# A change to a kernel

A Trainium2 kernel in Tile. Each change is traced through the code before it is run; then its result is given, and at the end why.

## The inputs

From the reference program:

~~~python
D_MODEL = 1024
BATCH = 1
SEQ = 512
DEPTH = 2
SSM_GROUP = 16
N_GROUPS = D_MODEL // SSM_GROUP
SSM_STATE = 64
N_HEADS = 16
HEAD_DIM = D_MODEL // N_HEADS
ATTN_DIM = N_HEADS * HEAD_DIM
D_FF = 4 * D_MODEL
Q_BLOCK = 128
N_A_LAYERS = DEPTH // 2
N_B_LAYERS = DEPTH - N_A_LAYERS
RMS_EPS = 1e-6
DT_MIN = 1e-3
DT_MAX = 1e-1
DEPTH_2 = 1
MEM_LEN = 256
DIFF_HEADS = 8
DIFF_HEAD_DIM = 64
DIFF_V_DIM = 2 * DIFF_HEAD_DIM
DIFF_QK_WIDTH = DIFF_HEADS * 2 * DIFF_HEAD_DIM
DIFF_WIDTH = DIFF_HEADS * DIFF_V_DIM
CONV_WIDTH = D_MODEL
CONV_K = 3
MEM_HEADS = 4
MEM_HEAD_DIM = 256
MEM_WIDTH = MEM_HEADS * MEM_HEAD_DIM
N_BRANCH = 3
D_FF_2 = 4 * D_MODEL
NORM_EPS = 1e-6
MASK_VALUE = -1e30
SPLIT_SIZES = (DIFF_QK_WIDTH, DIFF_QK_WIDTH, DIFF_WIDTH, 3 * CONV_WIDTH, MEM_WIDTH, N_BRANCH * D_MODEL)
SPLIT_POINTS = tuple(int(v) for v in np.cumsum(SPLIT_SIZES)[:-1])
PROJ_WIDTH = int(sum(SPLIT_SIZES))
_drawn_inputs = setup_inputs
def setup_inputs(seed=0):
    out = dict(first_inputs(seed))
    for name, value in second_inputs(seed + 1).items():
        if name != "x":
            out[name + "_2"] = value
    return out
def setup_inputs(seed=0):
    import zlib
    import numpy as np
    out = dict(_drawn_inputs(seed))
    spreads = {}
    factors = {'ssm_a_re': 64.0,
     'norm_mem_g_2': 8.0,
     'q_norm_g_2': 6.577,
     'k_norm_g_2': 6.163,
     'lam_k1_2': 2.997,
     'lam_q2_2': 24.141,
     'lam_k2_2': 64.0,
     'subln_g_2': 11.855,
     'mq_norm_g_2': 8.0,
     'mk_norm_g_2': 8.0,
     'norm_mlp_g_2': 3.802}
    for name, (base, spread) in spreads.items():
        noise = np.random.default_rng([zlib.crc32(name.encode()), seed]).standard_normal(out[name].shape)
        drawn = base * np.exp(spread * noise) if base else spread * noise
        out[name] = __import__('jax').numpy.asarray(drawn.astype(out[name].dtype))
    for name, factor in factors.items():
        out[name] = (out[name] * factor).astype(out[name].dtype)
    return out
~~~

## The kernel

This version passes the check below. Parts that the changes do not touch are left out, as marked.

~~~python
import math
from contextlib import ExitStack
import numpy as np
import concourse.bass as bass
import concourse.tile as tile
from concourse import mybir
F32 = mybir.dt.float32
F32R = mybir.dt.float32r
I32 = mybir.dt.int32
AF = mybir.ActivationFunctionType
ALU = mybir.AluOpType
AX = mybir.AxisListType
P = 128
S = 512
D = 1024
M = 256
EPS = 1e-6
NEG = -1e30
MAGIC = 12582912.0
LAM_INIT = 0.8 - 0.6 * math.exp(-0.3 * 0)
AHEAD = 2
UBUFS = 10
SQ = (0, 1, 2, 3)
WH = (3, 5, 7)
WO = (4, 6, 8)
NT = (1, 2, 3, 5, 7)
NF = (1, 2, 5)
NM = (2, 3, 4)
PAIR = "pair"
FG = 2
EA = ("a11", "s1", "a12")
SW = ("woo",)
N0 = (-16, -11, -10, -9, -8, -7, -6, -6, -4, -4, -3, -1)
N1 = (-10, -7, -6, -5, -4, -4, -3, -3, -2, -2, -1, 0)
LEAD = (N0, N1)
WB = 16
ME = ("PE", "Activation")
TB = 75 - WB
WE = {"1": 1, "2": 0, "3": 1, "4": 1, "a11": 0, "s1": 0, "a12": 0, "s2": 0, "a22": 0, "s4": 0, "s3": 0}
PAIRED = (0, 4, 1, 5, 2, 6, 3, 7)
EM = 0
VX = (0, 0)
DF = (1,)
WL = (1, 1)
FILL = (9, 0, 2, 0, 1, 1, 0, 0, 2, 3, 0, 1, 1, 0, 1, 1, 0, 0, 0, 0, 2, 0, 1, 1, 0, 0, 0, 0, 0, 1, 0, 0, 2, 0, 1, 1, 0, 0, 1, 0, 0, 0, 0, 0, 6, 0, 2, 2, 0, 2, 6, 5, 1, 3)
MULT, ADD, SUB, MAX, MIN = ALU.mult, ALU.add, ALU.subtract, ALU.max, ALU.min
C_MSK, C_SH, C_SF, C_LT, C_HM, C_END = 0, 128, 176, 224, 230, 246
GAINS = ("mlp0", "mlp1", "kv", "mix1", "fin", "mix2", "mlp2", "mem")
G_OFF = {n: 8 * i for i, n in enumerate(GAINS)}
O_QN, O_KN, O_SUB, O_MQ, O_MK, O_BG, O_CW, O_BF, O_END = 64, 65, 66, 67, 69, 71, 95, 119, 120
def const_pack():
    c = np.zeros((P, C_END), np.float32)
    r = np.arange(P)
    c[:, C_MSK:C_MSK + 128] = np.where(r[None, :] > r[:, None], NEG, 0.0)
    for h in range(2):
        c[64 * h:64 * h + 64, C_SH + 16 + h] = 1.0
    c[:, C_SF + 16] = 1.0
    k = (r % 64) // 16
    c[:, C_LT + 0] = k == 2
    c[:, C_LT + 1] = k == 3
    c[:, C_LT + 2] = k < 2
    c[:, C_LT + 3] = -1.0 * (k == 0)
    c[:, C_LT + 4] = -1.0 * (k == 1)
    c[:, C_LT + 5] = k > 1
    for h in range(16):
        c[:, C_HM + h] = r % 16 == h
    return c
def bc_pack():
    b = np.zeros((64, 2, 8, 128), np.float32)
    for m in range(8):
        for o in (0, 32):
            b[o + 2 * m, 0, m, 0:64] = 1.0
            b[o + 2 * m + 1, 0, m, 64:128] = 1.0
            b[o + m, 1, m, :] = 1.0
    return b
def layout(**a):
    o = {}
    f = lambda k: np.asarray(a[k])
    c = np.ascontiguousarray
    o["cst"] = const_pack()
    o["idb"] = np.concatenate([np.eye(P), np.kron(np.eye(8), np.ones((16, 16)))], axis=1).astype(np.float32)
    o["bcs"] = bc_pack()
    x = f("x")[0]
    o["xT"] = c(x.T.reshape(8, P, S).transpose(1, 0, 2))
    o["xU"] = c(x.reshape(64, 8, 64, 16)[:, ::-1].transpose(1, 3, 2, 0).reshape(P, 64, 64))
    o["memT"] = c(f("mem_2")[0].T.reshape(8, P, M).transpose(1, 0, 2))
    def pair(v):
        return v.reshape((32, 2, 64) + v.shape[2:]).transpose(
            (1, 2, 0) + tuple(range(3, 1 + v.ndim))).reshape((P, 32) + v.shape[2:])
    pa = np.empty((P, 3, 32), np.float32)
    pa[:, 0] = pair(np.broadcast_to(f("ssm_log_dt")[0][:, None], (64, 64)))
    pa[:, 1] = pair(f("ssm_a_re")[0])
    pa[:, 2] = pair(f("ssm_a_im")[0])
    o["spA"] = pa
    o["spB"] = np.stack([pair(f("ssm_b_re")[0]), pair(f("ssm_b_im")[0])], axis=1)
    o["spC"] = np.stack([pair(f("ssm_c_re")[0].transpose(0, 2, 1)),
                         pair(f("ssm_c_im")[0].transpose(0, 2, 1))], axis=1)
    gd = np.zeros((P, 2, 64), np.float32)
    gd[:16, 0] = f("mix_norm")[0].reshape(64, 16).T
    gd[:16, 1] = f("ssm_d")[0].reshape(64, 16).T
    o["gd"] = gd
    gb = f("mix_norm")[0].reshape(32, 2, 16).transpose(1, 0, 2)
    o["gB"] = c(np.repeat(gb, 64, axis=0))
    col = lambda v: v.reshape(-1, P).T
    pc = np.zeros((P, O_END), np.float32)
    for n, v in zip(GAINS, (f("mlp_norm")[0], f("mlp_norm")[1], f("kv_norm"), f("mix_norm")[1], f("final_norm"),
                            f("norm_mix_g_2")[0], f("norm_mlp_g_2")[0], f("norm_mem_g_2")[0])):
        pc[:, G_OFF[n]:G_OFF[n] + 8] = col(v)
    pc[:, O_QN] = np.tile(f("q_norm_g_2")[0], 2)
    pc[:, O_KN] = np.tile(f("k_norm_g_2")[0], 2)
    pc[:, O_SUB] = f("subln_g_2")[0]
    pc[:, O_MQ:O_MQ + 2] = col(f("mq_norm_g_2")[0])
    pc[:, O_MK:O_MK + 2] = col(f("mk_norm_g_2")[0])
    pc[:, O_BG:O_BG + 24] = col(f("b_gate_2")[0])
    for i in range(3):
        pc[:, O_CW + 8 * i:O_CW + 8 * i + 8] = col(f("conv_w_2")[0][i])
    pc[:, O_BF] = np.tile(f("b_f"), 8)
# ... lines 118 to 120 left out
    def stat(w):
        kk, n = w.shape
        return c(w.reshape(kk // D, 8, P, n // P, P).transpose(3, 0, 2, 1, 4))
    def mov(w):
        return c(w.reshape(4, 2, P, 2, S).transpose(3, 0, 2, 1, 4))
    wg = f("ssm_w_glu")[0].reshape(4, 8, 2, 16, 2 * D).transpose(0, 2, 1, 3, 4).reshape(D, 2 * D)
    o["glu"] = stat(wg)
    for l in range(2):
        o[f"w1_{l}"] = stat(f("mlp_w1")[l])
        o[f"w2_{l}"] = stat(f("mlp_w2")[l])
    o["w1_2"] = stat(f("w_mlp_in_2")[0])
    o["w2_2"] = stat(f("w_mlp_out_2")[0])
# ... lines 133 to 135 left out
    o["wf"] = stat(np.tile(kvf[:, 2 * D:], (1, 8)))
# ... lines 137 to 149 left out
class Ctx:
    def __init__(self, nc, tc, a):
        self.nc, self.tc, self.a = nc, tc, a
        self.es, self.pe_ = ExitStack(), ExitStack()
        self.cp = self.pool(self.es, "cp", 1)
        self.wp = self.pool(self.es, "wp", 2)
        self.sm = self.pool(self.es, "sm", 2)
        self.zp = self.pool(self.es, "zp", 16)
        self.pm = self.pool(self.es, "pm", 2, space=bass.MemoryType.PSUM)
        self.tp = self.pa = None
        self.due = []
        self.rest = nc.vector
        self.n = 0
    def pool(self, es, n, b, **k):
        return es.enter_context(self.tc.tile_pool(name=n, bufs=b, **k))
    def close(self):
        self.pe_.close()
        self.es.close()
    def nm(self, s):
        self.n += 1
        return f"{s}_{self.n}"
    def t(self, s="t", dt=F32):
        return self.tp.tile([P, S], dt, tag="t", name=self.nm(s), bufs=TB - UBUFS)
    def u(self, s="u", dt=F32):
        return self.tp.tile([P, S], dt, tag="u", name=self.nm(s), bufs=UBUFS)
    def x(self, s, dt=F32R):
        return self.zp.tile([P, S], dt, tag="z", name=self.nm(s))
    def ps(self, s="ps"):
        return self.pa.tile([P, S], F32, tag="at", name=self.nm(s))
    def psum(self, bufs, banks=0):
        self.pe_.close()
        self.pa = self.pool(self.pe_, "pa", bufs, space=bass.MemoryType.PSUM, reuse_waits="tile")
        if banks:
            t = [self.pa.tile([P, S], F32, tag=f"bank{i}", name=self.nm("bank"), bufs=1) for i in range(5)]
            self.bank = [(t[2 * i], t[2 * i + 1], t[4][:, 256 * i:256 * i + 256]) for i in range(2)]
    def acc(self, s="acc"):
        return self.pm.tile([P, S], F32, tag="acc", name=self.nm(s))
    def macc(self, s="macc"):
        return self.pq.tile([P, S], F32, tag="mem", name=self.nm(s))
    def load_consts(self):
        nc = self.nc
        self.cst = self.cp.tile([P, C_END], F32, name="cst")
        d = self.cp.tile([P, 256], F32, name="idb")
        nc.sync.dma_start(d, self.a["idb"])
        self.ident, self.blk = d[:, 0:128], d[:, 128:256]
        self.ones = self.cp.tile([P, 128], F32, name="ones")
        nc.vector.memset(self.ones, 1.0)
        self.pc = self.cp.tile([P, O_END], F32, name="pcol")
        self.cr = self.cp.tile([P, 256 + C_LT - C_SH], F32R, name="cstr")
        self.ident_r, self.mask_r, self.sel = self.cr[:, 0:128], self.cr[:, 128:256], self.cr[:, 256:]
    def load_more(self):
        nc = self.nc
        nc.sync.dma_start(self.cst, self.a["cst"])
        nc.scalar.copy(self.ident_r, self.ident)
        nc.scalar.copy(self.mask_r, self.cst[:, C_MSK:C_MSK + 128])
        nc.scalar.copy(self.sel, self.cst[:, C_SH:C_LT])
    def gain(self, n):
        return self.pc[:, G_OFF[n]:G_OFF[n] + 8]
# ... lines 208 to 220 left out
    def rsqrt(self, out, ms, pool, shape):
        y = pool.tile(shape, F32, name=self.nm("rq_y"), tag=f"rq_y{shape[1]}")
        p = pool.tile(shape, F32, name=self.nm("rq_p"), tag=f"rq_p{shape[1]}")
        self.newton(out, ms, y, p)
    def exp(self, out, x, pool, shape):
        v = self.nc.vector
        w = shape[1]
        mk = lambda n, dt=F32: pool.tile(shape, dt, name=self.nm(n), tag=f"{n}{w}")
        k, r, acc, xc, sc = mk("ek"), mk("er"), mk("ea"), mk("ex"), mk("es", I32)
# ... lines 230 to 239 left out
    def hilo(self, src, hi, lo):
        self.nc.scalar.copy(hi, src)
        self.nc.vector.tensor_tensor(lo, src, hi.bitcast(F32), SUB)
    def raw(self, ap):
        w = self.wp.tile([P, 8, 128], F32, tag="wraw", name=self.nm("wraw"), bufs=4)
        self.nc.sync.dma_start(w.rearrange("p a b -> p (a b)"), ap.rearrange("p a b -> p (a b)"))
        return w
    def plan(self):
        o = [("glu", (m + d, 0), None) for m in range(8) for d in (8, 0)]
        two = lambda n, m0, c=0: o.extend((n, ((m, c), (m + 1, c)), PAIR) for m in range(m0, m0 + 8, 2))
        def mlp(n):
            for c in range(4):
                o.extend((f"w1_{n}", (8 * c + m, 0), None) for m in PAIRED)
                two(f"w2_{n}", 0, c)
        mlp(0)
        v = lambda n, half, g: o.extend((n, (half, kp), g) for kp in range(4))
# ... lines 256 to 283 left out
        self.order, self.used, self.now, self.ready, self.steps, self.at = o, 0, 0, {}, [], []
        t = 0
        for i, (name, idx, x) in enumerate(o):
            self.at.append(t)
            if x == PAIR:
                self.steps.extend((t + d, i, f) for d, f in zip(LEAD[o[i - 1][2] == PAIR], self.combine(i, name, idx)))
                t += 7
            else:
                d = 4 * AHEAD
                for b, y in ((1, 4), (2, 5)):
                    if i >= b and o[i - b][2] == PAIR and (b == 1 or o[i - 1][2] != PAIR):
                        d = y
                self.steps.append((t - d, i, lambda i=i, name=name, idx=idx, x=x: self.parts(i, name, idx, x)))
# ... lines 297 to 299 left out
    def parts(self, i, name, idx, gain):
        ap = self.a[name][idx]
        w = self.raw(ap)
        if gain is not None:
            sh = list(ap.shape)
            o = sh[1] * idx[1]
            f = w.rearrange("p a b -> p (a b)").rearrange("p (a b) -> p a b", a=sh[1])
            g = self.gain(gain)[:, o:o + sh[1]] if sh[1] < 8 else self.gain(gain)
            self.nc.gpsimd.tensor_tensor(f, f, g.unsqueeze(2).to_broadcast(sh), MULT)
        hl = [self.narrow(w[:, 4 * j:4 * j + 4], self.rest) for j in range(2)]
        self.ready[i] = tuple([x[j] for x in hl] for j in range(2))
    def narrow(self, w, e):
        hi, lo = (self.hp.tile([P, S], F32R, tag="w", name=self.nm(n), bufs=WB) for n in ("whi", "wlo"))
        x, y = (t.rearrange("p (a b) -> p a b", b=128) for t in (hi, lo))
        self.nc.scalar.copy(x, w)
        e.tensor_tensor(y, w, x.bitcast(F32), SUB)
        return hi, lo
    def combine(self, i, name, idx):
# ... lines 318 to 320 left out
        def load():
            for o in range(2):
                ap = self.a[name][idx[o]]
                if name[:2] == "w2":
                    for k in range(2):
                        q[o + 1, k + 1] = self.t("pw")
                        self.nc.sync.dma_start(q[o + 1, k + 1], ap[:, 4 * k:4 * k + 4].rearrange("p a b -> p (a b)"))
                else:
                    w = self.raw(ap).rearrange("p a b -> p (a b)")
                    q[o + 1, 1], q[o + 1, 2] = w[:, 0:S], w[:, S:2 * S]
        def parts(n, key):
            def do():
                hi, lo = r[n] = [self.hp.tile([P, S], F32R, tag="w", name=self.nm(n), bufs=WB) for n in ("whi", "wlo")]
                self.nc.scalar.copy(hi, q[key])
                W[n].tensor_tensor(lo, q[key], hi.bitcast(F32), SUB)
            return do
        def sub(n, out, x, y, op=SUB):
            def do():
                if out not in q:
                    q[out] = self.u("ws")
                W[n].tensor_tensor(q[out], q[x], q[y], op)
            return do
        W = {n: (v, g_)[x] for n, x in WE.items()}
# ... lines 344 to 346 left out
    def supply(self, t):
        self.now = max(self.now, t)
        while self.steps and self.steps[-1][0] <= self.now:
            self.steps.pop()[2]()
    def weights(self, key):
        assert self.order[self.used] == key, (self.order[self.used], key)
        self.supply(self.at[self.used])
        self.used += 1
        return self.ready.pop(self.used - 1) if key[2] != PAIR else self.ready[self.used - 1]
    def later(self, n, fn):
        self.due.append([n, fn])
    def tick(self):
        now = []
        for d in self.due:
            d[0] -= 1
            if d[0] <= 0:
                now.append(d)
        self.due = [d for d in self.due if d[0] > 0]
        for d in now:
            d[1]()
    def flush(self):
        while self.due:
            self.tick()
    def group(self, name, idx, xs, fold=None, p=None):
        p, run = self.begin(name, idx, xs, fold, p)
        run(0, 8 * len(idx))
        return p
    def begin(self, name, idx, xs, fold=None, p=None):
        pe = self.nc.tensor
        self.tick()
        p = self.acc() if p is None else p
        last = 8 * len(idx) - 1
        w = {}
        def run(k0, k1):
            for i in range(k0, k1):
                if i // 8 not in w:
                    w[i // 8] = self.weights((name, idx[i // 8], fold))
                hi, lo = w[i // 8]
                k = i % 8
                if k and k % 2 == 0:
                    self.supply(self.now + 1)
                xh, xl = xs[0][i], xs[1][i]
                c = slice(128 * (k % 4), 128 * (k % 4) + 128)
                wh, wl = hi[k // 4][:, c], lo[k // 4][:, c]
                pe.matmul(p, wh, xh, start=i == 0, stop=False)
                pe.matmul(p, wh, xl, start=False, stop=False)
                pe.matmul(p, wl, xh, start=False, stop=i == last)
        return p, run
    def tokens(self, name, xs, half, fold=None, each=None):
        pe = self.nc.tensor
        acc = [self.ps("acv") for _ in range(4)]
# ... lines 398 to 412 left out
    def pair(self, name, idx, B, h1, h2, add, early=False):
        self.tick()
        w = self.weights((name, idx, PAIR))
        L, H = slice(0, 256), slice(256, 512)
        X, Y, Z, V = self.ps("sx")[:, L], self.ps("sy")[:, L], self.ps("sz")[:, L], self.acc("sv")[:, L]
        o = {11: h1[:, L], 12: h1[:, H], 21: h2[:, L], 22: h2[:, H]}
        seen = set()
        prods = {"a11": (X, 11, True, (11,)), "s1": (Y, "t1", True, (22,)), "a12": (Z, 21, True, (11,)),
                 "s2": (X, "t2", False, (12,)), "a22": (V, "t4", True, (21,)), "s4": (Y, 22, False, (12,)),
                 "s3": (X, "t3", False, (21, 22))}
        seq = [(a, range(4)) for a in prods]
        if early:
            seq = [(a, range(3)) for a in EA] + [(a, (3,)) for a in EA] + [x for x in seq if x[0] not in EA]
        for a, ks in seq:
            p, b, start, into = prods[a]
            hi, lo = w[a]
            for k in ks:
                xh, xl = B[b, k]
                c = slice(128 * k, 128 * k + 128)
                for i, (l, r) in enumerate(((hi, xh), (hi, xl), (lo, xh))):
                    self.nc.tensor.matmul(p, l[:, c], r, start=start and k == i == 0, stop=k == 3 and i == 2,
                                          skip_group_check=True)
            if k < 3:
                continue
            for q in into:
                add(o[q], p, q not in seen)
                seen.add(q)
            if a != "s3":
                self.supply(self.now + 1)
    def fresh(self, o, p, first):
        if first:
            self.nc.scalar.copy(o, p)
        else:
            self.nc.vector.tensor_tensor(o, p, o, ADD)
    def pair_new(self, name, idx, B, n="pn", early=False):
        o = self.t(n), self.t(n)
        self.pair(name, idx, B, *o, self.fresh, early)
        return o
    def quarters(self, B, k, e1, e2, make, e=None):
        v = e or self.nc.vector
        L, H = slice(0, 256), slice(256, 512)
# ... lines 454 to 466 left out
        B[11, k] = x, y
# ... lines 468 to 470 left out
        acc = [self.u("ssum") for _ in sums]
# ... lines 472 to 475 left out
                self.hilo(h[m], a, b)
            else:
                s_.activation(a, h[m], AF.Copy, scale=g[:, m:m + 1])
                v.scalar_tensor_tensor(b, h[m], g[:, m:m + 1], a.bitcast(F32), MULT, SUB)
            hi.append(a)
            lo.append(b)
            for i, (f, e) in enumerate(sums):
                q = sq[(len(sums) * m + i) % 4] if m else acc[i]
                s_.activation(q, h[m], AF.Square, scale=1.0 if f is None else f[:, m:m + 1])
                if m:
                    e.tensor_tensor(acc[i], acc[i], q, ADD)
        return (hi, lo), acc
    def halves(self, x, e):
        hi, lo = self.t("sh", F32R), self.t("sl", F32R)
        self.nc.scalar.copy(hi, x)
        e.tensor_tensor(lo, x, hi.bitcast(F32), SUB)
        return hi, lo
    def colsum(self, acc):
        p = self.ps("csum")
        for t in range(4):
            for i, x in enumerate(acc):
                self.nc.tensor.matmul(p[:, 2 * t:2 * t + 2], x[:, 128 * t:128 * t + 128], self.ones_r[:, 0:2],
                                      start=i == 0, stop=i == 1)
        return p[:, 0:8].rearrange("p (t x) -> p t x", x=2)[:, :, 0]
    def allsum(self, acc):
        p = self.ps("rbp")
        for i, x in enumerate(acc):
            self.nc.tensor.matmul(p, self.ones_r, x, start=i == 0, stop=i == 1)
        return p
    def small(self, n, w=4):
        return self.sm.tile([P, w], F32, tag=f"{n}{w}", name=self.nm(n))
    def diag(self, col):
        v = self.nc.vector
        dg, r = [], self.sm.tile([P, 2, 4], F32R, name=self.nm("dgc"), tag="dgc")
        v.tensor_copy(r[:, 0], col)
        v.tensor_tensor(r[:, 1], col, r[:, 0].bitcast(F32), SUB)
        for i in range(2):
            dg.append(self.t("dg", F32R))
            v.tensor_tensor(dg[i].rearrange("p (t q) -> p t q", q=P), self.ident.unsqueeze(1).to_broadcast([P, 4, P]),
                            r[:, i].bitcast(F32).unsqueeze(2).to_broadcast([P, 4, P]), MULT)
        return dg
    def bcast(self, dg, name="rb"):
        p = self.allsum(dg)
        rb = self.t(name)
        self.nc.scalar.copy(rb, p)
        return rb
    def rcol(self, p):
        ms, rc = self.small("ms"), self.small("rc")
        self.nc.vector.tensor_scalar(ms, p, 1.0 / D, EPS, MULT, ADD)
        self.rsqrt(rc, ms, self.sm, [P, 4])
        return rc
    def glu(self, x, zs):
        v, s_ = self.nc.vector, self.nc.scalar
        for m in range(8):
            early = self.ps if m < 2 else self.acc
            pg = self.group("glu", [(8 + m, 0)], zs, p=early())
            th = self.t("th")
            s_.activation(th, pg, AF.Tanh, scale=0.5)
            pv = self.group("glu", [(m, 0)], zs, p=early())
            v.scalar_tensor_tensor(th, th, 1.0, pv, ADD, MULT)
            v.scalar_tensor_tensor(x[m], th, 0.5, x[m], MULT, ADD)
        return x
    def mlp(self, h, n, out=None):
        v, s_, g_, pe = self.nc.vector, self.nc.scalar, self.nc.gpsimd, self.nc.tensor
        xs, (sq,) = self.split(h, self.gain(f"mlp{n}"), ((None, EM and g_ or v),))
        R, F, B, wait = {}, {}, {}, []
        L, H = slice(0, 256), slice(256, 512)
        def n0():
            R["q"] = self.halves(sq, g_)
        def n1():
            R["d"] = self.diag(self.rcol(self.colsum(R["q"])))
        def n2():
            R["b"] = self.bcast(R["d"])
            while wait:
                hidden(*wait.pop(0))
        for i, f in zip(NM, (n0, n1, n2)):
            self.later(i, f)
        def cut(src, n, k, o):
            if (n, k) not in B:
                B[n, k] = self.t(n, F32R), self.t(n, F32R)
            a, b = (x[:, 256 * o:256 * o + 256] for x in B[n, k])
            s_.copy(a, src)
            v.tensor_tensor(b, src, a.bitcast(F32), SUB)
            return a, b
        def hidden(src, k, half):
            e = self.t("e")
            v.scalar_tensor_tensor(e, src, 0.0, R["b"], MAX, MULT)
            s_.activation(e, e, AF.Square)
            if not half:
                t = self.u("t1")
                F[k] = e, t
                B[11, k] = cut(e[:, L], "b1t", k, 0)
                v.tensor_tensor(t[:, L], e[:, H], e[:, L], SUB)
                B["t1", k] = cut(t[:, L], "b1t", k, 1)
                return
            e1, t = F.pop(k)
            x, y = self.t("b2", F32R), self.t("b2", F32R)
            self.hilo(e, x, y)
            B[21, k], B[22, k] = (x[:, L], y[:, L]), (x[:, H], y[:, H])
            z = self.u("t2")
            v.tensor_tensor(z[:, L], e[:, H], t[:, L], SUB)
            v.tensor_tensor(z[:, H], e[:, L], z[:, L], SUB)
            x, y = self.t("t24", F32R), self.t("t24", F32R)
            self.hilo(z, x, y)
            B["t2", k], B["t4", k] = (x[:, L], y[:, L]), (x[:, H], y[:, H])
            v.tensor_tensor(t[:, H], e1[:, H], e[:, H], SUB)
            B["t3", k] = cut(t[:, H], "t3t", k // 2, k % 2)
        add = lambda o, p, first: v.tensor_tensor(o, p, o, ADD)
        with self.tc.manual_schedule(engines={getattr(mybir.EngineType, e) for e in ME}):
            for c in range(4):
                B.clear()
                first = []
                if c == 0 and FG:
                    first = [self.begin(f"w1_{n}", [(m, 0)], xs) for m in PAIRED[:FG]]
                    for r in ((0, 6), (6, 8)):
                        for x in first:
                            x[1](*r)
                for m in PAIRED:
                    p = first.pop(0)[0] if first else self.group(f"w1_{n}", [(8 * c + m, 0)], xs)
                    if "b" in R:
                        hidden(p, m % 4, m // 4)
                    else:
                        u = self.t("u")
                        s_.copy(u, p)
                        wait.append((u, m % 4, m // 4))
                for m in range(0, 8, 2):
                    self.pair(f"w2_{n}", ((m, c), (m + 1, c)), B, h[m], h[m + 1], add)
                    if c == 3 and out is not None:
                        self.nc.sync.dma_start(out[:, m], h[m])
                        self.nc.sync.dma_start(out[:, m + 1], h[m + 1])
    def scores(self, pairs, s):
        pe = self.nc.tensor
        X, Y, Z = self.bank[s]
        out = [Y[:, 0:128], Z, Y[:, 128:512], X]
        for qb in (1, 3, 0, 2):
            L = 128 * (qb + 1)
            for i, (l, r) in enumerate(pairs):
                pe.matmul(out[qb], l[:, 128 * qb:128 * qb + 128], r[:, 0:L], start=i == 0, stop=False,
                          skip_group_check=True)
            pe.matmul(out[qb][:, L - 128:L], self.ident_r, self.mask_r, start=False, stop=True,
                      skip_group_check=True)
        return out
    def softmax(self, sc, scale=None):
        v, s_ = self.nc.vector, self.nc.scalar
        X, Y, Z = (self.t(n) for n in ("px", "py", "pz"))
        o = [Y[:, 0:128], Z[:, 0:256], Y[:, 128:512], X]
        nm, su, rs = self.small("nm"), self.small("su"), self.small("rs")
        nm2 = nm if scale is None else self.small("nm2")
        for qs in ((1,), (3, 0, 2)) if scale is not None else ((1,), (3,), (0,), (2,)):
            for qb in qs:
                v.tensor_reduce(nm[:, qb:qb + 1], sc[qb], AX.X, MAX, negate=True)
            if scale is not None:
                c = slice(1, 2) if len(qs) == 1 else slice(0, 4)
                v.tensor_tensor(nm2[:, c], nm[:, c], scale[:, c], MULT)
            for qb in qs:
                c = slice(qb, qb + 1)
                s_.activation(o[qb], sc[qb], AF.Exp, bias=nm2[:, c], scale=1.0 if scale is None else scale[:, c],
                              accum_out=su[:, c])
        v.reciprocal(rs, su)
        return o, rs
    def transposed(self, pr, s, z=None):
        pe = self.nc.tensor
        X, Y, Z = self.bank[s]
        Z = Z if z is None else z
        o = [X, Y[:, 0:384], Z, Y[:, 384:512]]
        for kb in (0, 1, 3, 2):
            for qb in range(kb, 4):
                pe.transpose(o[kb][:, 128 * (qb - kb):128 * (qb - kb) + 128],
                             pr[qb][:, 128 * kb:128 * kb + 128], self.ident)
        hl = []
        for p, w in ((X, 512), (Y, 512), (Z, 256)):
            a, b = (self.t(n, F32R)[:, :w] for n in ("ph", "pl"))
            self.hilo(p, a, b)
            hl.append((a, b))
        return [hl[0], tuple(x[:, 0:384] for x in hl[1]), hl[2], tuple(x[:, 384:512] for x in hl[1])]
    def pv(self, o, pt, vh, vl):
        pe = self.nc.tensor
        for kb in range(4):
            ah, al = pt[kb]
            d = o[:, 128 * kb:512]
            pe.matmul(d, vh[kb], ah, start=kb == 0, stop=False, skip_group_check=True)
            pe.matmul(d, vh[kb], al, start=False, stop=False, skip_group_check=True)
            pe.matmul(d, vl[kb], ah, start=False, stop=kb == 3, skip_group_check=True)
    def normed(self, h, rb, g=None):
        v, xs = self.nc.vector, ([], [])
        def each(kp):
            for m in (2 * kp, 2 * kp + 1):
                n = self.u("xn")
                if g is None:
                    v.tensor_tensor(n, h[m], rb(), MULT)
                else:
                    v.scalar_tensor_tensor(n, h[m], g[:, m:m + 1], rb(), MULT, MULT)
                make = self.x if kp < 3 else lambda s: self.t(s, F32R)
                x, y = make("nh"), make("nl")
                self.hilo(n, x, y)
                xs[0].append(x)
                xs[1].append(y)
        return xs, each
    def token_parts(self, acc, rc):
        v, s_ = self.nc.vector, self.nc.scalar
        vh, vl = [], []
        for t in range(4):
            a, b = self.t("vh", F32R), self.t("vl", F32R)
            s_.activation(a, acc[t], AF.Copy, scale=rc[:, t:t + 1])
            v.scalar_tensor_tensor(b, acc[t], rc[:, t:t + 1], a.bitcast(F32), MULT, SUB)
            vh.append(a)
            vl.append(b)
        return vh, vl
# ... lines 684 to 696 left out
    def pv2(self, o, pt, vs):
        pe = self.nc.tensor
        for kb in range(4):
            ah, al = pt[kb]
            c = slice(128 * kb, 512)
            pe.matmul(o[:, c], vs[kb], ah, start=kb == 0, stop=False, skip_group_check=True)
            pe.matmul(o[0:64, c], vs[kb][:, 0:64], al, start=False, stop=kb == 3, skip_group_check=True)
    def fox(self, h):
# ... lines 705 to 709 left out
        N = {}
        hd = self.dp.tile([8, P, S], F32, name="hd")
        def n0():
            N["q"] = self.halves(sq, v)
            for m in range(8):
                nc.sync.dma_start(hd[m], h[m])
        def n1():
            N["c"] = self.rcol(self.colsum(N["q"]))
            N["d"] = self.diag(N["c"])
        def n2():
            N["b"] = self.bcast(N["d"])
        for i, f in zip(NF, (n0, n1, n2)):
            self.later(i, f)
        acc = self.tokens("wv", xs, 0, "kv")
# ... lines 724 to 739 left out
        L, R = self.t("L"), self.t("R")
# ... lines 741 to 784 left out
        def outputs():
            for i in range(2):
                part.append(self.begin("wo", [(i, 0)], (oh, ol)))
            for i in range(2):
                for k in range(0, 6, 2):
                    part[i][1](k, k + 2)
                    yield
            for i in range(2):
                part[i][1](6, 7)
                yield
        def fillers():
            for m in range(2, 8):
                yield from keys(m)
                yield from queries(m)
            yield from outputs()
# ... lines 800 to 802 left out
        def head(n):
            m, i = n // 2, n % 2
            k, q = kq[m][i], kq[m][2 + i]
            return self.softmax(self.scores([(q, k), (qb_[m % 2][i], kb_[m % 2][i])], i))
# ... lines 807 to 809 left out
        self.psum(1, 5)
        self.rest = WL[0]and g_ or v
        with self.tc.manual_schedule(engines={mybir.EngineType.PE}):
            sf = head(0)
# ... lines 814 to 850 left out
    def square_parts(self, z, fast=False):
        g_ = self.nc.gpsimd
        q, hi, lo = self.t("sq"), self.t("qh", F32R), self.t("ql", F32R)
        self.nc.scalar.activation(hi, z, AF.Square)
        if fast:
            self.nc.scalar.activation(q, z, AF.Square)
        else:
            g_.tensor_tensor(q, z, z, MULT)
        g_.tensor_tensor(lo, q, hi.bitcast(F32), SUB)
        return hi, lo
    def rms(self, qs, half, width, put, back=True, when=WH):
# ... lines 862 to 864 left out
        R = {}
        def sums():
            p = self.ps("rsum")
            n = 2 * len(qs)
            for k in range(n):
                o = c + 16 - w * (k // 2)
                pe.matmul(p[0:32, :], self.sel[:, o:o + 32], qs[k // 2][k % 2], start=k == 0, stop=k == n - 1)
            R["s"] = self.t("rsum")
            nc.scalar.copy(R["s"][0:32], p[0:32, :])
        def columns():
            p = self.ps("rcol")
            for t in range(4):
                pe.transpose(p[:, 32 * t:32 * t + 32], R["s"][0:32, 128 * t:128 * t + 128], self.ident[0:32, 0:32])
            r = R["c"] = self.sm.tile([P, 4, 32], F32, tag="rsqr", name=self.nm("rsqr"))
            nc.gpsimd.memset(r, 0.0)
            ms, y, z = (self.sm.tile([P, 4, 8], F32, tag=n, name=self.nm(n))[:, :, 0:nr] for n in ("rsqm", "rsqy", "rsqz"))
            v.tensor_scalar(ms, p[:, 0:128].rearrange("p (t r) -> p t r", r=32)[:, :, 0:nr], 1.0 / width, EPS, MULT, ADD)
            self.newton(r[:, :, 0:nr], ms, y, z)
            if not back:
                put(r, None)
        def rows():
            put(R["c"], self.rows_back(R["c"], 4))
        for i, f in zip(when, (sums, columns, rows) if back else (sums, columns)):
            self.later(i, f)
    def rows_back(self, r, n):
        p = self.ps("rback")
        for t in range(n):
            self.nc.tensor.transpose(p[0:32, 128 * t:128 * t + 128], r[:, t], self.ident)
        rh = self.t("rh", F32R)
        w = 128 * n
        self.nc.scalar.copy(rh[0:32, :w], p[0:32, :w])
        self.nc.vector.tensor_tensor(rh[32:64, :w], p[0:32, :w], rh[0:32, :w].bitcast(F32), SUB)
        return rh
    def rbc(self, rh, i, full, n=S):
        p = self.ps("rbc")
        b = self.bcs[(1 if full else 0) + i // 4][0:64, 128 * (i % 4):128 * (i % 4) + 128]
        self.nc.tensor.matmul(p[:, :n], b, rh[0:64, :n], start=True, stop=True)
        return p[:, :n]
    def ssm(self, es):
# ... lines 904 to 912 left out
        BUFS = {"zr": 2, "zi": 2, "vr": 2, "vi": 2, "wt": 2}
        def qt(n, tag=None, dt=F32):
            tag = tag or n
            return (vq if tag in ("vr", "vi", "vx", "y") else zq).tile([P, 8, 128], dt, name=self.nm(n), tag=tag, bufs=BUFS.get(tag, 1))
        self.scratch, self.past = lambda n, tag: qt(n, tag, F32R), 0
        pa = sp.tile([P, 3, 32], F32, name="spA")
        nc.sync.dma_start(pa, a["spA"])
        gd = sp.tile([P, 2, 64], F32, name="gd")
# ... lines 921 to 924 left out
        def fill():
            for _ in range(next(fills)):
                next(mem, None)
# ... lines 928 to 937 left out
        self.room = lambda n, q: sp.tile([P, 16, 64], F32R, name=n, tag=f"xu{q}", bufs=1)
        for q in range(4):
            t = sp.tile([P, 16, 64], F32, name=f"xu{q}", tag=f"xu{q}", bufs=1)
# ... lines 941 to 947 left out
        ldt, are, aim = pa[:, 0], pa[:, 1], pa[:, 2]
        T = sp.tile([P, 8, 256], F32, name="tt")
        hr, hi = (sp.tile([P, 8, 128], F32, name=f"hb{j}") for j in range(2))
        cb = sp.tile([P, 2, 8, 32], F32, name="cb")
        r8s = [sp.tile([P, 8, 64], F32, name=f"r8{i}") for i in range(2)]
# ... lines 953 to 961 left out
        def small(n, w):
            return sp.tile([P, w], F32, name=n)
        pr_ = self.ps("ssps")
        for q in range(4):
            sq = qt("sq", ("zr", "zi")[q % 2]).rearrange("p a b -> p (a b)").rearrange("p (g c) -> p g c", c=64)
            s_.activation(sq, xu[q], AF.Square)
            for i in range(2):
                pe.matmul(pr_, self.blk, sq[:, 8 * i:8 * i + 8].rearrange("p g c -> p (g c)"),
                          start=q == i == 0, stop=q == 3 and i == 1)
            if q % 2:
                fill()
# ... lines 973 to 986 left out
        W = 3 * 32
# ... lines 988 to 1016 left out
        lr, li, ls = (sp.tile([P, 9, 32], F32, name=n) for n in ("lr", "li", "ls"))
        m1, m2 = s2.tile([P, 4, 32], F32, name="m1", tag="kt"), s2.tile([P, 4, 32], F32, name="m2", tag="dg", bufs=1)
# ... lines 1019 to 1023 left out
        be = sp.tile([P, 2, 32], F32, name="be")
# ... lines 1025 to 1046 left out
        lb = [sp.tile([P, 8, 32], F32, name=f"lb{i}") for i in range(3)]
# ... lines 1048 to 1058 left out
        tab = [sp.tile([P, 2, 32, 8], F32, name=f"tab{i}") for i in range(3)]
        tlm = sp.tile([P, 32, 8], F32, name="tlm")
# ... lines 1061 to 1066 left out
        def tw(n, b=1):
            return s2.tile([P, 8, 64], F32, name=self.nm(n), tag=n, bufs=b)
        def cmul(e, re, im, tmp, tmp2, view, f, g):
            e.tensor_tensor(view(re), f[2], g[0], MULT)
            e.tensor_tensor(view(tmp), f[0], g[1], MULT)
            if tmp2 is not tmp:
                e.tensor_tensor(view(tmp2), f[1], g[2], MULT)
            e.tensor_tensor(im, re, tmp, ADD)
            if tmp2 is tmp:
                e.tensor_tensor(view(tmp2), f[1], g[2], MULT)
            e.tensor_tensor(re, re, tmp2, SUB)
# ... lines 1078 to 1081 left out
        def inputs(Q):
            zr, zi, x = qt("zr"), qt("zi"), qt("zx")
            cmul(v, zr, zi, x, qt("zy"), f4, [lv(t, 0, Q) for t in lb], [bv(t[:, gs(Q)]) for t in (bre, bd, bs)])
            st[Q]["z"] = (zr, zi)
        def scale(Q):
            (v if Q < 2 else g_).tensor_tensor(xu[Q], xu[Q], rU.unsqueeze(1).to_broadcast([P, 16, 64]), MULT)
        def tables(Q):
            ec, es_, x, r8 = tw("ec", 2), tw("es", 2), tw("tx"), r8s[Q % 2]
            vw = lambda t: t.rearrange("p g (a b) -> p g a b", b=8)
            hb_ = lambda t: t[:, gs(Q)].unsqueeze(3).to_broadcast([P, 8, 8, 8])
            lb_ = lambda t: t[:, gs(Q)].unsqueeze(2).to_broadcast([P, 8, 8, 8])
            cmul(g_, ec, es_, x, x, vw, [hb_(t) for t in th], [lb_(t) for t in tl])
            s_.copy(r8[:, :, 1:], rho8[:, 8 * Q:8 * Q + 8].unsqueeze(2).to_broadcast([P, 8, 63]))
            st[Q]["e"] = (ec, es_, r8)
        def outputs(Q):
            vr, vi, x = qt("vr"), qt("vi"), qt("vx")
            cmul(g_, vr, vi, x, x, f4, [lv(t, 1, Q) for t in (lr, li, ls)],
                 [bv(t[:, gs(Q)]) for t in (cre, cd, cs_)])
            st[Q]["v"] = (vr, vi)
        def ztaps(Q):
# ... lines 1102 to 1116 left out
            kk = s2.tile([P, 16, 16], F32, name=self.nm("kk"), tag="kk")
            kts = []
            for hf in range(2):
# ... lines 1120 to 1124 left out
                kt = s2.tile([P, 128], F32, name=self.nm("kt"), tag="kt")
# ... lines 1126 to 1146 left out
        def taps(Q):
            kk = st[Q]["k"]
            dg = s2.tile([16, 16, 16], F32, name=self.nm("dg"), tag="dg", bufs=1)
            v.tensor_tensor(dg, self.ident[0:16, 0:16].unsqueeze(1).to_broadcast([16, 16, 16]),
                            dU[0:16, 16 * Q:16 * Q + 16].unsqueeze(2).to_broadcast([16, 16, 16]), MULT)
            v.tensor_tensor(kk[0:16], kk[0:16], dg, ADD)
            for j in range(8):
                nc.sync.dma_start(T[16 * (7 - j):128, j, :], kk[0:16 * (j + 1)].rearrange("p g c -> p (g c)"))
# ... lines 1155 to 1197 left out
        def gelu(Q):
            y = st[Q]["y"]
            zt = [s2.tile([P, S], F32, name=self.nm("zt"), tag="zt") for _ in range(2)]
            for hf in range(2):
                p = self.acc("zp")
                for i in range(4):
                    pe.transpose(p[:, 128 * i:128 * i + 128], y[:, 4 * hf + i], self.ident)
                for g2 in range(2):
                    src = p.rearrange("p (j g c) -> p j g c", g=2, c=64)[:, :, g2]
                    dst = zt[g2].rearrange("p (c j) -> p j c", j=8)[:, 4 * hf:4 * hf + 4]
                    s_.activation(dst, src, AF.Gelu_apprx_tanh)
            st[Q]["t"] = zt
        def parts(Q):
            for zt in st[Q]["t"]:
                x, y = self.x("zh"), self.x("zl")
                self.hilo(zt, x, y)
                zh.append(x)
                zl.append(y)
# ... lines 1216 to 1270 left out
    def mem_kv(self):
        nc, v, s_, g_, pe, a = self.nc, self.nc.vector, self.nc.scalar, self.nc.gpsimd, self.nc.tensor, self.a
        self.mkd = self.dp.tile([4, P, S], F32, name="mkd")
        self.mvd = self.dp.tile([4, P, S], F32, name="mvd")
        mt, first = [], None
        for i in range(4):
            t = self.mp.tile([P, 2, M], F32, tag="mt", name=self.nm("mt"), bufs=4)
# ... lines 1278 to 1281 left out
        tmp = lambda n: self.mp.tile([P, S], F32, tag="mtmp", name=self.nm(n), bufs=3)
        def colsums(p, q, o, first, last):
            for t in range(2):
                for j in range(2):
                    pe.matmul(p[:, o + t:o + t + 1], q[:, M * j + 128 * t:M * j + 128 * t + 128], self.ones[:, 0:1],
                              start=first and j == t == 0, stop=last and j == 1, skip_group_check=True)
        qa = None
        for i in range(4):
# ... lines 1290 to 1297 left out
        ms, rc, mks = (self.cp.tile(sh, F32, name=n) for n, sh in (("mms", [P, 2]), ("mrc", [P, 2]), ("mks", [P, 2, 4])))
        def norm():
            p = self.macc("mcs")
            colsums(p, qa, 0, True, True)
            v.tensor_scalar(ms, p[:, 0:2], 1.0 / D, EPS, MULT, ADD)
            self.rsqrt(rc, ms, self.sm, [P, 2])
        yield
        late = None
        for h in range(4):
            z = tmp("mz")
            for j in range(2):
# ... lines 1309 to 1311 left out
                for k in range(8):
                    pe.matmul(p[:, :M], w[:, k], x[k], start=k == 0, stop=k == 7)
                    if k % 2 and k < 7:
                        yield
                s_.copy(z[:, M * j:M * j + M], p[:, :M])
                if j and late is not None:
                    late()
                    late = None
# ... lines 1320 to 1325 left out
            def late(q=q, h=h):
                p = self.macc("msum")
                colsums(p, q, 0, True, True)
                s_.copy(mks[:, :, h], p[:, 0:2])
# ... lines 1330 to 1332 left out
        VE = [(v, g_)[i] for i in VX]
        hi, lo = [], []
        for i in range(4):
# ... lines 1336 to 1339 left out
            l = self.mp.tile([P, S], F32R, tag="mt" if i else "mtmp", name=self.nm("vxl"), bufs=4 if i else 3)
# ... lines 1341 to 1345 left out
        for half in range(2):
            acc = [self.macc("mv") for _ in range(2)]
            for kp in range(4):
                w = self.raw(a["wmv"][half, kp]).rearrange("p a b -> p (a b)")
                wl = self.wp.tile([P, 8, 128], F32R, tag="wraw", name=self.nm("wmvl"), bufs=4).rearrange("p a b -> p (a b)")
# ... lines 1351 to 1353 left out
                for kk in range(2):
                    k, c = 2 * kp + kk, slice(S * kk, S * kk + S)
                    for t in range(2):
                        r = slice(128 * t, 128 * t + 128)
                        for i, (x_, w_) in enumerate(((hi, wh), (hi, wl), (lo, wh))):
                            pe.matmul(acc[t], x_[k][:, r], w_[:, c], start=k == i == 0, stop=k == 7 and i == 2)
                    if k < 7:
                        yield
# ... lines 1362 to 1366 left out
    def second(self, h):
# ... lines 1368 to 1371 left out
        gg = self.cp.tile([P, 8], F32, name="gg")
# ... lines 1373 to 1383 left out
        sc_ = self.cp.tile([P, 4 + 24], F32, name="scaled")
# ... lines 1385 to 1394 left out
        N = {}
        ms = self.small("ms2", 8)
        r1, r2, rc = self.small("r1"), self.small("r2"), self.small("r12")
        def n0():
            N["q1"] = self.halves(sq1, v)
            N["q2"] = self.halves(sq2, v)
        def n1():
            v.tensor_scalar(ms[:, 0:4], self.colsum(N["q1"]), 1.0 / D, EPS, MULT, ADD)
            self.rsqrt(r1, ms[:, 0:4], self.sm, [P, 4])
        def n2():
            v.tensor_tensor(ms[:, 4:8], r1, r1, MULT)
            v.tensor_tensor(ms[:, 4:8], ms[:, 4:8], self.colsum(N["q2"]), MULT)
            v.tensor_scalar(ms[:, 4:8], ms[:, 4:8], 1.0 / D, EPS, MULT, ADD)
            self.rsqrt(r2, ms[:, 4:8], self.sm, [P, 4])
            v.tensor_tensor(rc, r1, r2, MULT)
            N["d"] = self.diag(rc)
        def n3():
            N["b"] = self.bcast(N["d"], "rb12")
            N["d1"] = self.diag(r1)
        def n4():
            rb1 = self.bcast(N["d1"], "rb1")
            for m in range(8):
                x2 = self.t("x2")
                v.scalar_tensor_tensor(x2, h[m], gf[:, m:m + 1], rb1, MULT, MULT)
                nc.sync.dma_start(self.x2d[m], x2)
        for i, f in zip(NT, (n0, n1, n2, n3, n4)):
            self.later(i, f)
        acc = self.tokens("wvd", xs, 0)
        vh, vl = self.token_parts(acc, rc)
        xn, each = self.normed(h, lambda: N["b"], gg)
        acc = self.tokens("wvd", xs, 1, None, each)
        vd = self.dp.tile([8, P, S], F32, name="vd")
# ... lines 1427 to 1434 left out
        def steps(run):
            for k in range(0, 8, 2):
                if k == 4:
                    self.tick()
                run(k, k + 2)
                if k < 6:
                    yield
# ... lines 1442 to 1474 left out
        def gate(br, m):
            p, run = self.begin("win", [(56 + 8 * br + m, 0)], xs)
            yield from steps(run)
            th = self.t("th")
            s_.activation(th, p, AF.Tanh, scale=0.5, bias=sc_[:, 4 + 8 * br + m:5 + 8 * br + m])
            ths[br, m] = th
            yield
# ... lines 1482 to 1497 left out
        def fillers():
            for n in range(9, 16):
                yield from project(n)
            for m in range(8):
                yield from gate(0, m)
            for m in range(8):
                yield from mqueries(m)
        more = fillers()
        def fill(n):
            for _ in range(n):
                next(more, None)
        def scored(hd, s):
            q, k, l = qk[hd][s]
            return self.scores([(q, k), (q, l)], s)
        def softmaxed(hd, s, sc):
            return self.softmax(sc, cols[hd // 2][:, :, 2 * (hd % 2) + s])
        oraw, osq, oh, ol = [], [], [], []
        self.rest = WL[1] and g_ or v
        with self.tc.manual_schedule(engines={mybir.EngineType.PE}):
            for n in range(9):
# ... lines 1518 to 1563 left out
        mkr = self.cp.tile([P, 2, 32], F32, name="mksr")
        g_.memset(mkr, 0.0)
        y, q = (self.sm.tile([P, 2, 4], F32, name=self.nm(n), tag=n) for n in ("mny", "mnq"))
        self.newton(mkr[:, :, 0:4], mks, y, q)
        while len(zm) < 8:
            fill(1)
            if len(zm) in (3, 6) and len(oh) < 4 * (len(zm) // 3):
                for hd in range(len(oh), len(oh) + 4):
                    p = self.rbc(N["o", hd // 4], hd % 4, True)
# ... lines 1573 to 1580 left out
        X = {}
        L, H = slice(0, 256), slice(256, 512)
# ... lines 1583 to 1604 left out
        mrd = self.dp.tile([8, P, S], F32, name="mrd")
# ... lines 1606 to 1657 left out
        def fill(n):
            for _ in range(n):
                jobs.pop(0)()
# ... lines 1661 to 1725 left out
        def merges(w, src, make, br, after=lambda k: None):
            if w in SW:
                B = {}
# ... lines 1729 to 1746 left out
        def merged(m, br, p):
            th = ths.pop((br, m))
            v.scalar_tensor_tensor(th, th, 1.0, p, ADD, MULT)
            if br == 2:
                x = self.t("mrg")
                nc.sync.dma_start(x, mrd[m])
                mrg.append(x)
            v.tensor_tensor(mrg[m], mrg[m], th, ADD)
# ... lines 1755 to 1757 left out
        BO = {}
        merges("wco", ys, self.x if "wco" in SW else tr, 1, lambda k: "woo" in SW and self.quarters(BO, k, mrg[2 * k], mrg[2 * k + 1], tr))
        out = []
        for m in range(8):
# ... lines 1762 to 1764 left out
        if "woo" in SW:
            add = lambda o, p, first: v.scalar_tensor_tensor(o, p, 0.5, o, MULT, ADD)
            for m in range(0, 8, 2):
                self.pair("woo", ((m, 0), (m + 1, 0)), BO, out[m], out[m + 1], add, m == 0)
        else:
            ms_, _ = self.split(mrg)
# ... lines 1771 to 1774 left out
INS = ("cst", "idb", "bcs", "xT", "xU", "memT", "spA", "spB", "spC", "gd", "gB", "pcol", "lamv", "glu", "w1_0", "w2_0", "w1_1",
       "w2_1", "w1_2", "w2_2", "wk", "wv", "wf", "wq", "wo", "win", "wvd", "wmk", "wmv", "wao", "wco", "wmo", "woo")
def program(nc, tc, a):
    K = Ctx(nc, tc, a)
    K.load_consts()
    K.plan()
    K.dp = K.es.enter_context(tc.tile_pool(name="dp", bufs=1, space=bass.MemoryType.DRAM))
    with ExitStack() as es:
        K.x2d = K.dp.tile([8, P, S], F32, name="x2d")
        with tc.manual_schedule(engines={mybir.EngineType.PE}):
            zs = K.ssm(es)
    with ExitStack() as es:
        K.hp = K.pool(es, "hp", WB, reuse_waits="tile")
        K.ones_r = K.pool(es, "op", 1, reuse_waits="tile").tile([P, 128], F32R, name="ones_r")
# ... lines 1789 to 1803 left out
def kernel(**inputs):
# ... lines 1805 to 1809 left out
    for n in INS:
        a[n] = nc.dram_tensor(n, arrays[n].shape, mybir.dt.from_np(arrays[n].dtype), kind="ExternalInput").ap()
    a["y"] = nc.dram_tensor("y", (P, 8, S), F32, kind="ExternalOutput").ap()
# ... lines 1813 to 1818 left out
~~~

## The check

Each version is built for the chip and then run in the instruction-level simulator with its race detector on. The run must end, and the outputs must be finite and agree with the reference within bounds. A version can fail by a data race, a semaphore race, a deadlock, NaN or inf, wrong values, a read of memory that it has not written, or a refusal by the build. The simulator fills memory that was never written with NaN and refuses most reads of bytes that still belong to an earlier tile. Tile gives a tile its slot at its first write; tiles of one tag take their slots in the order in which the code first writes them, while other ready work may be reordered; a deadlock over slots is found when the kernel is built.

## Change 1, to the kernel above

~~~diff
--- before.py
+++ after.py
@@ -25,9 +25,9 @@
 WO = (4, 6, 8)
 NT = (1, 2, 3, 5, 7)
 NF = (1, 2, 5)
-NM = (2, 3, 4)
+NM = (2, 4, 5)
 PAIR = "pair"
-FG = 2
+FG = 3
 EA = ("a11", "s1", "a12")
 SW = ("woo",)
 N0 = (-16, -11, -10, -9, -8, -7, -6, -6, -4, -4, -3, -1)
~~~

### Trace

1. The diff by hunk.
 - `NM = (2, 3, 4)` becomes `(2, 4, 5)`. It sets the tick counts at which `n0`, `n1` and `n2` run in `mlp` (halves, colsum and diag, broadcast; tags "t" and "at", and `R["q"]`, `R["d"]`, `R["b"]`).
 - `FG = 2` becomes `3`. It sets how many w1 groups of block c == 0 are begun together: tag "acc" in pool `pm`, tag "w" in `hp`, and the matmul order on PE.

2. `NM`, ticks run by hand. `begin` calls `self.tick()` once and `group` calls `begin`. With FG = 3 the three begins make ticks 1, 2 and 3, before any w1 matmul is written. `n0` fires at tick 2, inside the second begin, and only splits `sq`. `n1` fires at tick 4, in the `group` for PAIRED[3], and `n2` at tick 5, in the `group` for PAIRED[4].

3. Question: is some `R` key read before it is set? `n1` reads `R["q"]` (set at tick 2 < 4) and `n2` reads `R["d"]` (4 < 5). In the m loop, trips 0 to 2 pop from `first` with no tick, so `"b" in R` is false and each `p` is copied to a "u" tile and appended to `wait`. Trip 3 ticks to 4, with the same result. Trip 4 ticks to 5, where `n2` sets `R["b"]` and drains four entries in the order 0, 4, 1, 5. The (k=0, half 0) call puts `F[0]` before the (k=0, half 1) call pops it, and likewise for k=1. The key order holds on every trip through 7.

4. Weight keys under FG = 3. `run(0, 6)` on each group calls `self.weights((name, idx[0], fold))` once, for PAIRED[0], [1], [2], and `plan` lists w1 in PAIRED order, so the assertion holds. The second pass, `run(6, 8)`, finds `w[0]` already cached.

5. Tag "acc". `acc` is `self.pm.tile([P, S], F32, tag="acc", ...)` with no `bufs` of its own, and the pool is `self.pool(self.es, "pm", 2, ...)`: two slots. Three tiles p0, p1 and p2 are now named by the three begins. The `tile()` call takes no slot; the first write does, which is the `start=i == 0` matmul of `run(0, 6)`.

6. The written order, from `for r in ((0, 6), (6, 8)): for x in first: x[1](*r)`:
 - p0 k 0–5: takes slot A.
 - p1 k 0–5: takes slot B.
 - p2 k 0–5: needs a third slot.
 - p0 k 6–7, p1 k 6–7, p2 k 6–7.
 - only then the m loop, whose `s_.copy(u, p)` reads p0.

7. Question: can p2 obtain a slot? A slot returns once every access of its tile is done. For p0 those are the matmuls of k 6 and 7 and the copy to "u". All of them are written after p2's first matmul. With FG = 2 the second pass followed p1 directly, so two slots sufficed, and the next `group` came after both evacuations could run.

8. Question: could the scheduler move p0's k 6–7 ahead of p2's first matmul? The block stands under `self.tc.manual_schedule(engines=...)` with `ME = ("PE", "Activation")`, so PE keeps the written order. p2's k 0 matmul therefore waits on p0's release, while p0's remaining matmuls sit behind it on the same engine. p1 is in the same position, so slot B does not come free either. That is a cycle with no way out.

9. Tag "w", `WB=16`. Each w1 item takes four tiles: two `narrow` calls, hi and lo each. Three open groups hold 12. Prefetch of two items ahead (`d = 4 * AHEAD`) asks for 20 by the third group, so Activation would also stall on a fifth item until p0's k 6–7 ends. Activation is in written order too, and this adds a wait on the same stuck matmuls. Alone it might have resolved, since p2's own weights come before it; the left-out lines of `plan` fix the exact step.

10. Operand legality. No new operand kind appears. Each group still writes one [128, 512] fp32 tile, which is one 2 KiB bank by the Trainium skill's PSUM page, so the two slots are two banks and a third group has no bank of its own in this tag.

11. Weighing. The `NM` edit is consistent with the larger `FG`. The `FG` edit opens three accumulations on a two-slot tag, interleaved in fixed PE order, so the third first-write waits for a release behind itself. It is certain on every schedule and is met at the first `mlp` call, while the build allots slots; no value is compared before that. The forecast is a deadlock found by the build.

Verdict before the run: it deadlocks (chance of passing: 3 in 100).

### Result

The version deadlocked.

~~~text
DeadlockException: Deadlock detected!
Tile rsqr_2932_14362 (needed by I-14363, InstMemset from kernel.py::879) is waiting for a slot of tag 'rsqr' of pool 'sm' (bufs=2); all of that tag's slots are held by rsqr_2743_13573, rsqr_2821_13889.
Tile acc_416_2305 (needed by I-2372, InstMatmult from kernel.py::391) is waiting for a slot of tag 'acc' of pool 'pm' (bufs=2); all of that tag's slots are held by acc_412_2299, acc_415_2304.
Tile whi_433_2398 (needed by I-2400, InstTensorCopy from kernel.py::314) is waiting for a slot of tag 'w' of pool 'hp' (bufs=16); all of that tag's slots are held by whi_382_2178, whi_389_2215, whi_418_2308, whi_420_2312, whi_423_2336, whi_425_2340, whi_428_2364, whi_430_2368, wlo_383_2179, wlo_390_2216, wlo_419_2309, wlo_421_2313, wlo_424_2337, wlo_426_2341, wlo_429_2365, wlo_431_2369.
Tile wraw_607_3268 (needed by I-3269, InstDMACopy from kernel.py::245) is waiting for a slot of tag 'wraw' of pool 'wp' (bufs=4); all of that tag's slots are held by wraw_432_2396, wraw_449_2475, wraw_489_2601, wraw_602_3219.
If the tiles on a line above must be live at the same time, raise bufs= for their tag or give some of them another tag.
  line 1813, in kernel: with tile.TileContext(nc, schedule_with_timeline_sim=True) as tc:
~~~

## Trying a fix

Steps 5 to 8 found it: acc_416 is p2, and acc_412 and acc_415 are p0 and p1 on the two `acc` slots. `FG = 3` needs a third bank. As in `glu`, `self.ps` can supply one; `at` must already hold three tiles for `pair`.

~~~diff
--- before.py
+++ after.py
@@ -587,5 +587,6 @@
                 first = []
                 if c == 0 and FG:
-                    first = [self.begin(f"w1_{n}", [(m, 0)], xs) for m in PAIRED[:FG]]
+                    first = [self.begin(f"w1_{n}", [(m, 0)], xs, p=self.ps("w1p") if i > 1 else None)
+                             for i, m in enumerate(PAIRED[:FG])]
                     for r in ((0, 6), (6, 8)):
                         for x in first:
~~~

Now p2 starts in an `at` bank, PE reaches k 6 and 7 of p0, and the copies to `u` free `acc` before PAIRED[3]. Tag `w` can advance too: the halves for k 0 to 3 come free early. The printed `colsum` and `bcast` each take one more `at` tile, after p2. The risk is a tight `at`, `t` or `u` count resting on left-out lines; the added demand is one bank and a few temporaries, so passing is likely. Chance of passing: 86 in 100.

The patched version passed the check.

The run confirms that a third bank ends the deadlock, with `FG = 3` and the new `NM` both kept; it is a simulator run, not one on a chip. The patch cures the fault. It gives up one `at` bank until the copy of p2, and `i > 1` is tied to the two slots of `acc`. The copy of p2 is written in trip 2, before the tick of trip 3 that calls `colsum` and the later one that calls `bcast`, so neither needs a bank while p2 must keep its own. The number of `at` slots is set in left-out lines, and the run bears out that it suffices.

## Why change 1 failed

The deciding rule is that tiles which must be live together need as many slots as there are tiles. It comes from the code, with two slots in "pm" and PE held in written order by `manual_schedule`, and from the message.

Before the change `FG = 2` protected these lines: a third "acc" tile was first written only after the second pass and the readers of the first. The new `NM` did not cause the halt.

On a chip. The build stops while the instructions are being ordered, so no program exists and nothing reaches a chip.

The trace in hindsight. Steps 5 to 8 decided it, and the run of the patched version agrees: with the third group in another tag, the same order on PE goes through.

Step 9 is false in three phrases: "Three open groups hold 12", "asks for 20 by the third group" and "a fifth item". `hi[k // 4]` reads the first half-tiles last at k = 3, so the two started groups hold two tiles each and the unstarted third holds four, 8 in all. Two prefetched items add 8, which makes 16, and whi_433 likely belongs to the sixth item. The held names agree: whi_382 and whi_389 are lone halves.

Step 9 also rested on left-out lines of `plan`, as it said. Its side wait on "w" does appear in the message, and it went away in the patched version with no edit to that tag.

To carry over. When a change keeps more tiles of one tag open at once in an engine's fixed order, go to each first write and count the earlier tiles of the tag whose last access must come after it. Those and the new tile must fit the tag's slots. Where an operand is held in several tiles, count each tile by its own last read.
